# A change to a kernel

A Trainium2 kernel in Tile for eight cores. Each change is traced through the code before it is run; then its result is given, and at the end why.

## The inputs

From the reference program:

~~~python
D_MODEL = 1024
BATCH = 1
SEQ = 1024
DEPTH = 1
RMS_EPS = 1e-6
SSD_D_INNER = 2 * D_MODEL
SSD_HEADDIM = 64
SSD_N_HEADS = SSD_D_INNER // SSD_HEADDIM
SSD_N_GROUPS = 4
SSD_D_STATE = 128
SSD_CONV = 4
SSD_CHUNK = 128
SSD_CONV_DIM = SSD_D_INNER + 2 * SSD_N_GROUPS * SSD_D_STATE
MLSTM_N_HEADS = 4
MLSTM_D_V = 2 * D_MODEL
MLSTM_D_QK = D_MODEL
MLSTM_HEAD_V = MLSTM_D_V // MLSTM_N_HEADS
MLSTM_HEAD_QK = MLSTM_D_QK // MLSTM_N_HEADS
MLSTM_CONV = 4
MLSTM_CHUNK = 128
D_FF = -(-(8 * D_MODEL) // (3 * 256)) * 256
IN_SPLITS = (SSD_D_INNER,
             SSD_CONV_DIM,
             SSD_N_HEADS,
             2 * MLSTM_D_QK,
             MLSTM_D_V,
             MLSTM_D_V,
             2 * MLSTM_N_HEADS,
             2 * D_MODEL)
D_IN_PROJ = sum(IN_SPLITS)
kernel_name = "hybrid_ssd_mlstm_gated_adaln_block"
_first_inputs = setup_float32
_narrow_inputs = setup_float32
~~~

The reference program's inputs, by name, type and shape, before any split over the cores:

~~~text
x: bfloat16 [1, 1024, 1024]
c: bfloat16 [1, 1024]
w_ada: bfloat16 [1, 1024, 6144]
b_ada: bfloat16 [1, 6144]
w_in: bfloat16 [1, 1024, 13352]
ssd_conv_w: bfloat16 [1, 4, 3072]
ssd_conv_b: bfloat16 [1, 3072]
ssd_dt_bias: bfloat16 [1, 32]
ssd_a_log: bfloat16 [1, 32]
ssd_d: bfloat16 [1, 32]
ssd_norm_w: bfloat16 [1, 2048]
mlstm_conv_w: bfloat16 [1, 4, 2048]
mlstm_conv_b: bfloat16 [1, 2048]
mlstm_if_bias: bfloat16 [1, 8]
mlstm_norm_w: bfloat16 [1, 2048]
w_branch_ssd: bfloat16 [1, 2048, 1024]
w_branch_mlstm: bfloat16 [1, 2048, 1024]
w_out: bfloat16 [1, 1024, 1024]
w_ffn_in: bfloat16 [1, 1024, 5632]
w_ffn_out: bfloat16 [1, 2816, 1024]
final_norm_w: bfloat16 [1024]
~~~

## The kernel

This version passes the check below.

~~~python
import math
from contextlib import ExitStack
import concourse.bass as bass
import concourse.tile as tile
from concourse import mybir
from concourse.kernels.custom_comms import mesh
from concourse.replica_groups import get_cc_xor_peer_info
BF = mybir.dt.bfloat16
F32 = mybir.dt.float32
ALU = mybir.AluOpType
AF = mybir.ActivationFunctionType
ALL = [list(range(8))]
EPS = 1e-6
N1, N2, N3, N4 = 3, 10, 12, 12
ARENA = 176 * 1024
dt_bytes = {BF: 2, F32: 4}
LN16 = math.log(16.0)
C_Z, C_XS, C_B, C_C, C_DT = 0, 2048, 4096, 4608, 5120
C_Q, C_K, C_V, C_O, C_IF, C_G = 5152, 6176, 7200, 9248, 11296, 11304
def input_shard_spec():
    return {}
def kernel(tc, ins, outs):
    nc = tc.nc
    V, S, P, T = nc.vector, nc.scalar, nc.gpsimd, nc.tensor
    ds = bass.ds
    es = ExitStack()
    E = mybir.EngineType
    ENG = {E.PE, E.Activation, E.DVE, E.Pool}
    def route(arm, rank):
        info = get_cc_xor_peer_info(arm.logical, (arm.logical % 8) ^ rank, node_id_4=arm.node_id_4)
        return dict(pid=info.peer_pid, routing_id=info.peer_routing_id, dma_engine_mask=info.peer_dma_mask)
    def engines_between(arm, src, dst):
        base = arm.logical - arm.logical % 8
        info = get_cc_xor_peer_info(base + src, src ^ dst, node_id_4=arm.node_id_4)
        return bin(info.peer_dma_mask).count("1")
    es.enter_context(tc.manual_schedule(engines={E.SP}))
    man = tc.manual_schedule(engines=ENG)
    man.__enter__()
    pid = nc.sync.partition_id()
    const = es.enter_context(tc.sbuf_pool(name="const", bufs=1))
    mix2 = es.enter_context(tc.sbuf_pool(name="mix2", bufs=2))
    mix3 = es.enter_context(tc.sbuf_pool(name="mix3", bufs=3))
    arena = es.enter_context(tc.sbuf_pool(name="arena", bufs=1))
    pp = es.enter_context(tc.psum_pool(name="pp", bufs=3))
    ptr = es.enter_context(tc.psum_pool(name="ptr", bufs=2))
    psm = es.enter_context(tc.psum_pool(name="psm", bufs=3))
    held = {}
    def place(size, top=False):
        spans = sorted(held.values())
        edges = [(0, 0)] + spans + [(ARENA, ARENA)]
        holes = [(a[1], b[0]) for a, b in zip(edges, edges[1:]) if b[0] - a[1] >= size]
        if not holes:
            return None
        return holes[-1][1] - size if top else holes[0][0]
    def at(name, shape, dt, top=False):
        n = dt_bytes[dt]
        for d in shape[1:]:
            n *= d
        n = -(-n // 32) * 32
        off = place(n, top)
        assert off is not None, (name, n, sorted((v, k) for k, v in held.items()))
        held[name] = (off, off + n)
        return arena.tile(list(shape), dt, name=name, offset=off)
    def rel(*names):
        for name in names:
            del held[name]
    def mm(shape=(128, 512), dt=F32, name="mm"):
        return pp.tile(list(shape), dt, name="mm", tag="mm")
    def sm(shape=(128, 512), dt=F32):
        return psm.tile(list(shape), dt, name="sm", tag="sm")
    def trp(shape=(128, 8, 128), dt=BF):
        return ptr.tile(list(shape), dt, name="tr", tag="tr")
    w_in = ins["w_in"][0].rearrange("(k p) c -> p k c", p=128)
    w_ada = ins["w_ada"][0].rearrange("(k p) c -> p k c", p=128)
    crow8 = const.tile([8, 128], BF, name="crow8")
    nc.sync.dma_start(out=crow8[:], in_=ins["c"][0].rearrange("(k p) -> k p", p=128))
    wada1 = at("wada1", [128, 8, 256], BF)
    nc.sync.dma_start(out=wada1[:], in_=w_ada[:, :, ds(pid * 256, 256)])
    bada = at("bada", [1, 768], BF)
    nc.sync.dma_start(out=bada[:, 0:256], in_=ins["b_ada"][:, ds(pid * 256, 256)])
    x_sb = at("x_sb", [128, 8, 1024], BF)
    xv = ins["x"][0].rearrange("(c p) d -> p c d", p=128)
    for c in range(0, 8, 2):
        nc.sync.dma_start(out=x_sb[:, c:c + 2, :], in_=xv[:, c:c + 2, :])
    identf = const.tile([128, 128], F32, name="identf")
    P.memset(identf[:], 0.0)
    P.affine_select(out=identf[:], in_=identf[:], pattern=[[-1, 128]], compare_op=ALU.not_equal, fill=1.0, base=0, channel_multiplier=1)
    ident = const.tile([128, 128], BF, name="ident")
    V.tensor_copy(ident[:], identf[:])
    nhalf = const.tile([128, 8], F32, name="nhalf")
    P.memset(nhalf[:], -0.5)
    onesf = const.tile([128, 128], F32, name="onesf")
    P.memset(onesf[:], 1.0)
    ones = const.tile([128, 128], BF, name="ones")
    P.memset(ones[:], 1.0)
    triuf = const.tile([128, 128], F32, name="triuf")
    P.affine_select(out=triuf[:], in_=onesf[:], pattern=[[1, 128]], compare_op=ALU.is_ge, fill=0.0, base=0, channel_multiplier=-1)
    triu = const.tile([128, 128], BF, name="triu")
    V.tensor_copy(triu[:], triuf[:])
    strict = const.tile([128, 128], BF, name="strict")
    P.affine_select(out=strict[:], in_=onesf[:], pattern=[[-1, 128]], compare_op=ALU.is_ge, fill=0.0, base=-1, channel_multiplier=1)
    nl16 = const.tile([128, 1], F32, name="nl16")
    P.memset(nl16[:], -LN16)
    cps = trp((128, 8))
    T.transpose(cps[:], crow8[:], ident[0:8, 0:8])
    cact = const.tile([128, 8], BF, name="cact")
    S.activation(cact[:], cps[:], AF.Silu)
    m1 = sm((1, 256))
    for k in range(8):
        T.matmul(m1[:], lhsT=cact[:, k:k + 1], rhs=wada1[:, k, :], start=k == 0, stop=k == 7)
    mrow1 = at("mrow1", [1, 256], F32)
    V.tensor_add(mrow1[:], m1[:], bada[:, 0:256])
    mall1 = at("mall1", [8, 256], F32)
    mesh.tile_mesh_allgather_device(tc, mall1[:], mrow1[:], "R p f -> S (R p) f", replica_groups=ALL)
    gate = const.tile([1, 4], F32, name="gate")
    nc.sync.dma_start(out=gate[0:1, 0:1], in_=mrow1[0:1, 0:1])
    def load_w(name, segs, n):
        t = at(name, [128, 8, n], BF)
        o = 0
        for off, w in segs:
            nc.sync.dma_start(out=t[:, :, o:o + w], in_=w_in[:, :, ds(off, w)])
            o += w
        return t
    hd = pid // 2
    par = pid % 2
    wv6 = load_w("wv6", [(C_V + pid * 256, 256), (C_DT + pid * 4, 4), (C_IF + 4 + hd, 1), (C_IF + hd, 1)], 262)
    prow = const.tile([1, 16], BF, name="prow")
    nc.sync.dma_start(out=prow[:, 0:4], in_=ins["ssd_dt_bias"][:, ds(pid * 4, 4)])
    nc.sync.dma_start(out=prow[:, 4:5], in_=ins["mlstm_if_bias"][:, ds(4 + hd, 1)])
    nc.sync.dma_start(out=prow[:, 5:6], in_=ins["mlstm_if_bias"][:, ds(hd, 1)])
    nc.sync.dma_start(out=prow[:, 6:10], in_=ins["ssd_a_log"][:, ds(pid * 4, 4)])
    drow = const.tile([1, 4], BF, name="drow")
    nc.sync.dma_start(out=drow[:], in_=ins["ssd_d"][:, ds(pid * 4, 4)])
    wbc = load_w("wbc", [(C_B + par * 512 + hd * 128, 128)], 128)
    cw = at("cw", [5, 5, 128], BF)
    cwf = cw[:].rearrange("t b c -> t (b c)")
    for (wsrc, off, b0, n) in ((ins["mlstm_conv_w"][0], par * 1024 + hd * 256, 0, 256), (ins["ssd_conv_w"][0], pid * 256, 256, 256),
                               (ins["ssd_conv_w"][0], 2048 + par * 512 + hd * 128, 512, 128)):
        nc.sync.dma_start(out=cwf[0:4, b0:b0 + n], in_=wsrc[:, ds(off, n)])
    for (bsrc, off, b0, n) in ((ins["mlstm_conv_b"], par * 1024 + hd * 256, 0, 256), (ins["ssd_conv_b"], pid * 256, 256, 256),
                               (ins["ssd_conv_b"], 2048 + par * 512 + hd * 128, 512, 128)):
        nc.sync.dma_start(out=cwf[4:5, b0:b0 + n], in_=bsrc[:, ds(off, n)])
    wqk = load_w("wqk", [(C_Q + par * 1024 + hd * 256, 256)], 256)
    wxs = load_w("wxs", [(C_XS + pid * 256, 256)], 256)
    wada2 = at("wada2", [128, 8, 512], BF)
    nc.sync.dma_start(out=wada2[:], in_=w_ada[:, :, ds(2048 + pid * 512, 512)])
    nc.sync.dma_start(out=bada[:, 256:768], in_=ins["b_ada"][:, ds(2048 + pid * 512, 512)])
    fnrow = at("fnrow", [1, 1024], BF)
    nc.sync.dma_start(out=fnrow[:], in_=ins["final_norm_w"][:].unsqueeze(0))
    nrow = at("nrow", [32, 128], BF)
    nc.sync.dma_start(out=nrow[0:16, :], in_=ins["ssd_norm_w"][0].rearrange("(k p) -> k p", p=128))
    nc.sync.dma_start(out=nrow[16:32, :], in_=ins["mlstm_norm_w"][0].rearrange("(k p) -> k p", p=128))
    wzo = load_w("wzo", [(C_Z + pid * 256, 256), (C_O + pid * 256, 256)], 512)
    wg = load_w("wg", [(C_G + pid * 256, 256)], 256)
    xown = const.tile([128, 1024], BF, name="xown")
    nc.sync.dma_start(out=xown[:], in_=ins["x"][0, ds(pid * 128, 128), :])
    ssx = const.tile([128, 8], F32, name="ssx")
    rsx = const.tile([128, 8], F32, name="rsx")
    sqa = at("sqa", [128, 1024], BF)
    sqv = at("sqv", [128, 1024], BF)
    dgx = at("dgx", [128, 8, 128], BF)
    def stats(c, on_dve):
        if on_dve:
            V.scalar_tensor_tensor(sqv[:], x_sb[:, c, :], 1.0, x_sb[:, c, :], op0=ALU.mult, op1=ALU.mult, accum_out=ssx[:, c:c + 1])
        else:
            S.activation(sqa[:], x_sb[:, c, :], AF.Square, accum_out=ssx[:, c:c + 1])
    def rstd_x(hf):
        hs = slice(4 * hf, 4 * hf + 4)
        V.tensor_scalar(rsx[:, hs], ssx[:, hs], 1.0 / 1024, EPS, op0=ALU.mult, op1=ALU.add)
        P.tensor_tensor(rsx[:, hs], rsx[:, hs], nhalf[:, 0:4], op=ALU.pow)
    def diag_x(hf):
        for c in range(4 * hf, 4 * hf + 4):
            V.tensor_scalar(dgx[:, c, :], ident[:], rsx[:, c:c + 1], None, op0=ALU.mult)
    hT = [at("hT%d" % hf, [128, 8, 512], BF) for hf in range(2)]
    def x_t(hf, k):
        tp = mm((128, 4, 128)) if k % 2 else trp((128, 4, 128), F32)
        for j in range(4):
            T.matmul(tp[:, j, :], lhsT=x_sb[:, 4 * hf + j, k * 128:(k + 1) * 128], rhs=dgx[:, 4 * hf + j, :], start=True, stop=True)
        return tp[:].rearrange("p c t -> p (c t)")
    def x_evac(hf, k, tpf, on_dve):
        dst = hT[hf][:, k, :]
        if on_dve:
            V.tensor_scalar(dst, tpf, sc1[:, k:k + 1], sh1[:, k:k + 1], op0=ALU.mult, op1=ALU.add)
        else:
            S.activation(dst, tpf, AF.Identity, scale=sc1[:, k:k + 1], bias=sh1[:, k:k + 1])
    for c in range(4):
        stats(c, c % 2 == 1)
    rstd_x(0)
    diag_x(0)
    mps = sm((128, 2, 8))
    for j in range(2):
        T.transpose(mps[:, j, :], mall1[:, j * 128:(j + 1) * 128], identf[0:8, 0:8])
    sh1 = const.tile([128, 8], F32, name="sh1")
    V.tensor_copy(sh1[:].rearrange("p (r j) -> p j r", j=2), mps[:, :, 0:4])
    sc1 = const.tile([128, 8], F32, name="sc1")
    V.tensor_scalar(sc1[:].rearrange("p (r j) -> p j r", j=2), mps[:, :, 4:8], 1.0, None, op0=ALU.add)
    stats(4, False)
    stats(5, True)
    stats(6, False)
    for k in range(8):
        x_evac(0, k, x_t(0, k), k % 2 == 0)
        if k == 1:
            stats(7, False)
            rstd_x(1)
        if k == 4:
            diag_x(1)
    for k in range(8):
        x_evac(1, k, x_t(1, k), k % 2 == 0)
    pbc = sm((128, 16))
    T.matmul(pbc[:, 0:10], lhsT=ones[0:1, :], rhs=prow[:, 0:10], start=True, stop=True)
    par = const.tile([128, 16], F32, name="par")
    V.tensor_copy(par[:, 0:10], pbc[:, 0:10])
    dbc = sm((128, 4))
    T.matmul(dbc[:], lhsT=ones[0:1, :], rhs=drow[:], start=True, stop=True)
    dcol = const.tile([128, 4], F32, name="dcol")
    V.tensor_copy(dcol[:], dbc[:])
    rel("wada1", "x_sb", "mrow1", "mall1", "sqa", "sqv", "dgx")
    wbs = ins["w_branch_ssd"][0].rearrange("(k p) c -> p k c", p=128)
    wbm = ins["w_branch_mlstm"][0].rearrange("(k p) c -> p k c", p=128)
    wou = ins["w_out"][0].rearrange("(k p) c -> p k c", p=128)
    wfi = ins["w_ffn_in"][0].rearrange("(k p) c -> p k c", p=128)
    wfo = ins["w_ffn_out"][0].rearrange("(k p) c -> p k c", p=128)
    plan = [(wbs[:, 4 * i:4 * i + 4, :], 4, 1024) for i in range(4)]
    plan += [(wbm[:, 4 * i:4 * i + 4, :], 4, 1024) for i in range(4)]
    plan += [(wou[:, 4 * i:4 * i + 4, :], 4, 1024) for i in range(2)]
    for j in range(6):
        n = 512 if j < 5 else 256
        plan += [(wfi[:, :, j * 512:j * 512 + n], 8, n), (wfi[:, :, 2816 + j * 512:2816 + j * 512 + n], 8, n)]
    for q in range(6):
        nb = 4 if q < 5 else 2
        plan += [(wfo[:, 4 * q:4 * q + nb, :], nb, 1024)]
    wtiles = []
    done = [0]
    def pump(cap):
        while len(wtiles) < len(plan) and len(wtiles) - done[0] < cap:
            i = len(wtiles)
            src, a, b = plan[i]
            if place(a * b * 2, True) is None:
                return
            t = at("w%d" % i, [128, a, b], BF, True)
            nc.sync.dma_start(out=t[:], in_=src)
            wtiles.append(t)
    def used(n=1, cap=N4):
        for _ in range(n):
            rel("w%d" % done[0])
            done[0] += 1
        pump(cap)
    pump(N1)
    vext = [at("vext%d" % hf, [128, 4, 257], BF) for hf in range(2)]
    for t in vext:
        P.memset(t[:, :, 256:257], 1.0)
    raw6 = at("raw6", [128, 8, 6], F32)
    for c in range(8):
        ps = mm()
        for k in range(8):
            T.matmul(ps[:, 0:262], lhsT=hT[c // 4][:, k, c % 4 * 128:c % 4 * 128 + 128], rhs=wv6[:, k, :], start=k == 0, stop=k == 7)
        S.copy(vext[c // 4][:, c % 4, 0:256], ps[:, 0:256])
        V.tensor_tensor(raw6[:, c, :], ps[:, 256:262], par[:, 0:6], op=ALU.add)
    mine = at("mine", [128, 3, 1024], BF)
    pair = at("pair", [128, 2, 3, 1024], BF)
    xsT = at("xsT", [128, 2, 1024], BF)
    qT = [pair[:, 0, b, :] for b in range(2)]
    kT = [pair[:, 1, b, :] for b in range(2)]
    bT, cT = pair[:, 0, 2, :], pair[:, 1, 2, :]
    blocks = [(wbc, 0, 4, mine[:, 2, :]), (wqk, 0, 0, mine[:, 0, :]), (wqk, 1, 1, mine[:, 1, :]),
              (wxs, 0, 2, xsT[:, 0, :]), (wxs, 1, 3, xsT[:, 1, :])]
    cwc = const.tile([128, 5, 6], F32, name="cwc")
    dgc = at("dgc", [128, 5, 4, 128], BF)
    pres = [at("pre%d" % i, [128, 1028], BF) for i in range(5)]
    for t in pres:
        P.memset(t[:, 0:4], 0.0)
    nwc = const.tile([128, 32], F32, name="nwc")
    diagd = const.tile([128, 2, 128], BF, name="diagd")
    def conv_params():
        cwp = trp((128, 5, 6))
        for b in range(5):
            T.transpose(cwp[:, b, 0:5], cw[:, b, :], ident[0:5, 0:5])
        V.tensor_copy(cwc[:, :, 0:5], cwp[:, :, 0:5])
        for (_, _, ci, _) in blocks:
            P.affine_select(out=dgc[:, ci], in_=cwc[:, ci, 0:4].unsqueeze(2).broadcast_to([128, 4, 128]),
                            pattern=[[0, 4], [1, 128]], compare_op=ALU.is_equal, fill=0.0, base=0, channel_multiplier=-1)
        P.affine_select(out=diagd[:].rearrange("p b (j e) -> p (b j) e", e=64), in_=dcol[:].unsqueeze(2).broadcast_to([128, 4, 64]),
                        pattern=[[0, 2], [64, 2], [1, 64]], compare_op=ALU.is_equal, fill=0.0, base=0, channel_multiplier=-1)
    def proj_block(i):
        wt, bi, ci, dst = blocks[i]
        pre = pres[i]
        for hf in range(2):
            ps = mm()
            for k in range(8):
                T.matmul(ps[:], lhsT=wt[:, k, bi * 128:(bi + 1) * 128], rhs=hT[hf][:, k, :], start=k == 0, stop=k == 7)
            V.tensor_copy(pre[:, 4 + hf * 512:4 + (hf + 1) * 512], ps[:])
    def conv_dve(i):
        wt, bi, ci, dst = blocks[i]
        pre = pres[i]
        acc = at("acc%d" % i, [128, 1024], BF)
        tmp = at("tmp%d" % i, [128, 1024], BF)
        V.tensor_scalar(acc[:], pre[:, 4:1028], cwc[:, ci, 3:4], cwc[:, ci, 4:5], op0=ALU.mult, op1=ALU.add)
        V.tensor_scalar(tmp[:], pre[:, 2:1026], cwc[:, ci, 1:2], None, op0=ALU.mult)
        V.tensor_add(acc[:], acc[:], tmp[:])
        V.scalar_tensor_tensor(acc[:], pre[:, 3:1027], cwc[:, ci, 2:3], acc[:], op0=ALU.mult, op1=ALU.add)
        V.scalar_tensor_tensor(acc[:], pre[:, 1:1025], cwc[:, ci, 0:1], acc[:], op0=ALU.mult, op1=ALU.add)
        S.activation(dst, acc[:], AF.Silu)
    def conv_block(i):
        wt, bi, ci, dst = blocks[i]
        pre = pres[i]
        for hf in range(2):
            ps = trp((128, 512), F32)
            for s in range(4):
                T.matmul(ps[:], lhsT=dgc[:, ci, s, :], rhs=pre[:, 1 + s + hf * 512:513 + s + hf * 512], start=s == 0, stop=s == 3)
            S.activation(dst[:, hf * 512:(hf + 1) * 512], ps[:], AF.Silu, bias=cwc[:, ci, 4:5])
    A = TOT = None
    coef = const.tile([128, 5], F32, name="coef")
    V.memset(coef[:, 4:5], -1.0)
    ab = at("ab", [128, 8, 5], F32)
    sp5 = at("sp5", [128, 8, 5], F32)
    l5 = at("l5", [128, 8, 5], F32)
    cum = at("cum", [128, 2, 8, 5], F32)
    A, TOT = cum[:, 0], cum[:, 1]
    dec = at("dec", [128, 8, 4], F32)
    expA = at("expA", [128, 8, 4], F32)
    expT = at("expT", [128, 8, 4], F32)
    lft = at("lft", [128, 8], F32)
    z8 = at("z8", [128, 8], F32)
    bg = at("bg", [128, 8], F32)
    u = at("u", [128, 8], F32)
    mrow = at("mrow", [1, 1024], F32)
    mc = at("mc", [128, 8], F32)
    mend = at("mend", [128, 9], F32)
    dtm = at("dtm", [128, 8, 128], BF)
    wib = at("wib", [128, 8, 128], BF)
    wst = at("wst", [128, 8], F32)
    spc = at("spc", [128, 8], F32)
    emt = at("emt", [128, 8], F32)
    gma = [at("gma%d" % hf, [128, 4, 4, 128], BF) for hf in range(2)]
    vw = [at("vw%d" % hf, [128, 4, 257], BF) for hf in range(2)]
    V.memset(z8[:], 0.0)
    V.memset(mend[:, 0:1], 0.0)
    def gs1():
        S.activation(coef[:, 0:4], par[:, 6:10], AF.Exp)
        V.tensor_scalar(coef[:, 0:4], coef[:, 0:4], -1.0, None, op0=ALU.mult)
        t5 = raw6[:, :, 0:5]
        V.tensor_scalar(raw6[:, :, 4:5], raw6[:, :, 4:5], -1.0, None, op0=ALU.mult)
        V.scalar_tensor_tensor(ab[:], t5, -1.0, t5, op0=ALU.mult, op1=ALU.max)
        S.activation(ab[:], ab[:], AF.Exp, scale=-1.0)
        S.activation(ab[:], ab[:], AF.Ln, bias=1.0)
        V.scalar_tensor_tensor(sp5[:], t5, 0.0, ab[:], op0=ALU.max, op1=ALU.add)
        V.tensor_tensor(l5[:], sp5[:], coef[:].unsqueeze(1).broadcast_to([128, 8, 5]), op=ALU.mult)
    def gs2():
        cps2 = sm((128, 80))
        l5f = l5[:].rearrange("p c h -> p (c h)")
        T.matmul(cps2[:, 0:40], lhsT=triuf[:], rhs=l5f, start=True, stop=True)
        T.matmul(cps2[:, 40:80], lhsT=onesf[:], rhs=l5f, start=True, stop=True)
        V.tensor_copy(cum[:].rearrange("p a c h -> p (a c h)"), cps2[:])
        V.tensor_copy(lft[:], TOT[:, :, 4])
        V.tensor_tensor_scan(bg[:], lft[:], z8[:], 0.0, op0=ALU.add, op1=ALU.add)
        V.tensor_sub(bg[:], bg[:], lft[:])
        V.tensor_add(bg[:], bg[:], A[:, :, 4])
        V.tensor_sub(u[:], raw6[:, :, 5], bg[:])
        V.tensor_sub(dec[:], TOT[:, :, 0:4], A[:, :, 0:4])
        S.activation(dec[:], dec[:], AF.Exp)
        V.tensor_mul(dec[:], dec[:], sp5[:, :, 0:4])
        S.activation(expA[:], A[:, :, 0:4], AF.Exp)
        S.activation(expT[:], TOT[:, :, 0:4], AF.Exp)
    def gs_dr():
        for c in range(8):
            P.affine_select(out=gma[c // 4][:, c % 4], in_=l5[:, c, 0:4].unsqueeze(2).broadcast_to([128, 4, 128]),
                            pattern=[[0, 4], [1, 128]], compare_op=ALU.is_ge, fill=0.0, base=0, channel_multiplier=-1)
    def gs_dm(cs):
        for c in cs:
            gmf = gma[c // 4][:, c % 4].rearrange("p h l -> p (h l)")
            dm = sm()
            T.matmul(dm[:], lhsT=strict[:], rhs=gmf, start=True, stop=True)
            S.activation(gmf, dm[:], AF.Exp)
    def gs3():
        for hf in range(2):
            up = sm((1, 512))
            for j in range(4):
                T.transpose(up[:, j * 128:(j + 1) * 128], u[:, hf * 4 + j:hf * 4 + j + 1], identf[:])
            V.tensor_tensor_scan(mrow[:, hf * 512:(hf + 1) * 512], up[:], z8[0:1, 0:1].broadcast_to([1, 512]),
                                 0.0 if hf == 0 else mrow[:, 511:512], op0=ALU.max, op1=ALU.max)
    def gs4():
        mcp = sm((128, 8))
        for c in range(8):
            T.matmul(mcp[:, c:c + 1], lhsT=mrow[:, c * 128:(c + 1) * 128], rhs=onesf[0:1, 0:1], start=True, stop=True)
        V.tensor_copy(mc[:], mcp[:])
        for hf in range(2):
            mb = sm((128, 4, 128))
            T.matmul(mb[:].rearrange("p a b -> p (a b)"), lhsT=onesf[0:1, :], rhs=mrow[:, hf * 512:(hf + 1) * 512], start=True, stop=True)
            dtf = at("dtf%d" % hf, [128, 4, 128], F32)
            V.tensor_copy(mend[:, 1 + hf * 4:5 + hf * 4], mb[:, :, 127])
            for j in range(4):
                c = hf * 4 + j
                V.tensor_scalar(dtf[:, j, :], mb[:, j, :], u[:, c:c + 1], 0.0, op0=ALU.subtract, op1=ALU.max)
                S.activation(wib[:, c, :], mb[:, j, :], AF.Exp, scale=-1.0, bias=mend[:, c:c + 1])
            S.activation(dtm[:, hf * 4:hf * 4 + 4, :], dtf[:], AF.Exp, scale=-1.0, bias=nl16[:])
        P.affine_select(out=dtm[:], in_=dtm[:], pattern=[[0, 8], [1, 128]], compare_op=ALU.is_ge, fill=0.0, base=0, channel_multiplier=-1)
        V.tensor_sub(wst[:], u[:], mend[:, 1:9])
        S.activation(wst[:], wst[:], AF.Exp, bias=nl16[:])
        V.tensor_sub(spc[:], mend[:, 0:8], mend[:, 1:9])
        S.activation(spc[:], spc[:], AF.Exp)
        V.tensor_add(emt[:], bg[:], mc[:])
        S.activation(emt[:], emt[:], AF.Exp, scale=-1.0)
        for c in range(7):
            V.tensor_scalar(vw[c // 4][:, c % 4, :], vext[c // 4][:, c % 4, :], wst[:, c:c + 1], None, op0=ALU.mult)
    mall2 = at("mall2", [8, 512], F32)
    sh2 = const.tile([128, 8], F32, name="sh2")
    sc2 = const.tile([128, 8], F32, name="sc2")
    gbc = at("gbc", [128, 3, 1024], BF)
    def mod2a():
        m2 = sm((1, 512))
        for k in range(8):
            T.matmul(m2[:], lhsT=cact[:, k:k + 1], rhs=wada2[:, k, :], start=k == 0, stop=k == 7)
        mrow2 = at("mrow2", [1, 512], F32)
        V.tensor_add(mrow2[:], m2[:], bada[:, 256:768])
        mesh.tile_mesh_allgather_device(tc, mall2[:], mrow2[:], "R p f -> S (R p) f", replica_groups=ALL)
    def mod2b():
        mps2 = sm((128, 4, 8))
        for j in range(4):
            T.transpose(mps2[:, j, :], mall2[:, j * 128:(j + 1) * 128], identf[0:8, 0:8])
        V.tensor_copy(sh2[:].rearrange("p (r j) -> p j r", j=4), mps2[:, :, 2:4])
        V.tensor_scalar(sc2[:].rearrange("p (r j) -> p j r", j=4), mps2[:, :, 4:6], 1.0, None, op0=ALU.add)
        nps = sm((128, 32), BF)
        T.transpose(nps[:], nrow[:], ident[0:32, 0:32])
        V.tensor_copy(nwc[:, 0:16], nps[:, 0:16])
        V.tensor_scalar(nwc[:, 16:32], nps[:, 16:32], 0.5, None, op0=ALU.mult)
        gb = at("gb", [8, 512], BF)
        V.tensor_copy(gb[:], mall2[:])
        for i in range(2):
            for hf in range(2):
                ps = sm()
                r = (0, 6)[i] + hf
                T.matmul(ps[:], lhsT=ident[0:8, r:r + 1].broadcast_to([8, 128]), rhs=gb[:], start=True, stop=True)
                S.activation(gbc[:, i, hf * 512:(hf + 1) * 512], ps[:], AF.Copy, scale=(0.5, 1.0)[i])
        for hf in range(2):
            ps = sm()
            T.matmul(ps[:], lhsT=ones[0:1, :], rhs=fnrow[:, hf * 512:(hf + 1) * 512], start=True, stop=True)
            S.copy(gbc[:, 2, hf * 512:(hf + 1) * 512], ps[:])
    cbm = at("cbm", [128, 8, 128], BF)
    def cb_all():
        for hf in range(2):
            cb = sm((128, 4, 128))
            for j in range(4):
                c = hf * 4 + j
                T.matmul(cb[:, j, :], lhsT=bT[:, c * 128:(c + 1) * 128], rhs=cT[:, c * 128:(c + 1) * 128], start=True, stop=True)
            V.tensor_tensor(cbm[:, hf * 4:hf * 4 + 4, :], cb[:], triu[:].unsqueeze(1).broadcast_to([128, 4, 128]), op=ALU.mult)
    def exchange():
        with tc.collective(replica_groups=ALL, shared_outs=[pair[:]], sems=1, stream="pair") as cc:
            for arm in tc.SwitchCoreId([E.Pool]):
                r = arm.logical % 8
                for to in (r ^ 1, r):
                    cc.remote_dma(pair[:, r % 2], mine[:], remote_sem=cc.sems[0], **route(arm, to))
                n = engines_between(arm, r ^ 1, r) + engines_between(arm, r, r)
                cc.wait_inc(cc.sems[0], n, acquire=[pair[:]])
    gs1()
    gs_dr()
    proj_block(0)
    conv_params()
    gs2()
    proj_block(1)
    gs3()
    gs_dm(range(8))
    gs4()
    proj_block(2)
    proj_block(3)
    conv_block(0)
    conv_block(1)
    conv_block(2)
    rel("dtf0", "dtf1", "mrow")
    conv_dve(3)
    proj_block(4)
    exchange()
    mod2a()
    conv_dve(4)
    man.__exit__(None, None, None)
    cb_all()
    qs = at("qs", [128, 2, 8, 128], BF)
    for b in range(2):
        V.tensor_mul(qs[:, b].rearrange("p c l -> p (c l)"), qT[b], wib[:].rearrange("p c l -> p (c l)"))
    rel("wib", "dgc", "pre0", "pre1", "pre2", "pre3", "pre4", "mine", "wv6", "wbc", "wxs", "wqk", "cw")
    rel("acc3", "tmp3", "acc4", "tmp4", "bada", "wada2", "mrow2")
    ysend = at("ysend", [128, 8, 258], BF)
    gsend = at("gsend", [128, 8, 256], BF)
    msend = at("msend", [128, 8, 258], BF)
    hst = at("hst", [128, 256], F32)
    hstb = at("hstb", [128, 256], BF)
    cst = at("cst", [128, 2, 257], F32)
    cstb = at("cstb", [128, 2, 257], BF)
    st = {}
    print("MAP", sorted((v[0]//1024, (v[1]-v[0])/1024, k) for k, v in held.items() if v[1]-v[0]>900)); pump(N2); print(len(wtiles))
    def stage0(c):
        cs = slice(c * 128, (c + 1) * 128)
        zo = mm()
        for k in range(8):
            T.matmul(zo[:], lhsT=hT[c // 4][:, k, c % 4 * 128:c % 4 * 128 + 128], rhs=wzo[:, k, :], start=k == 0, stop=k == 7)
        zs = mix2.tile([128, 256], BF, name="zs")
        S.activation(zs[:], zo[:, 0:256], AF.Silu)
        to = mix3.tile([128, 256], BF, name="to")
        S.activation(to[:], zo[:, 256:512], AF.Tanh, scale=0.5)
        tp = trp()
        T.transpose(tp[:, 0, :], xsT[:, 0, cs], ident[:])
        T.transpose(tp[:, 1, :], xsT[:, 1, cs], ident[:])
        T.transpose(tp[:, 2, :], bT[:, cs], ident[:])
        T.transpose(tp[:, 3, :], kT[0][:, cs], ident[:])
        T.transpose(tp[:, 4, :], kT[1][:, cs], ident[:])
        bk = mix3.tile([128, 5, 128], BF, name="bk")
        S.copy(bk[:], tp[:, 0:5, :])
        xv = bk[:, 0:2, :].rearrange("p b (h e) -> p (b h) e", e=64)
        xdt = mix2.tile([128, 4, 64], BF, name="xdt")
        P.tensor_tensor(xdt[:], xv, sp5[:, c, 0:4].unsqueeze(2).broadcast_to([128, 4, 64]), op=ALU.mult)
        xd = mix2.tile([128, 4, 64], BF, name="xd")
        P.tensor_tensor(xd[:], xv, dec[:, c, :].unsqueeze(2).broadcast_to([128, 4, 64]), op=ALU.mult)
        gm = mix2.tile([128, 4, 128], BF, name="gm")
        V.tensor_tensor(gm[:], gma[c // 4][:, c % 4], cbm[:, c, :].unsqueeze(1).broadcast_to([128, 4, 128]), op=ALU.mult)
        st[c] = (zs, to, bk, xdt, xd, gm)
    def ssd(c):
        cs = slice(c * 128, (c + 1) * 128)
        zs, to, bk, xdt, xd, gm = st[c]
        yd = sm((128, 512))
        for b in range(2):
            T.matmul(yd[:, b * 128:(b + 1) * 128], lhsT=xsT[:, b, cs], rhs=diagd[:, b, :], start=b == 0, stop=False, skip_group_check=True)
        for h in range(4):
            T.matmul(yd[:, h * 64:(h + 1) * 64], lhsT=gm[:, h, :], rhs=xdt[:, h, :], start=False, stop=h == 3, skip_group_check=True)
        y1 = mix2.tile([128, 256], BF, name="y1")
        if c > 0:
            T.matmul(yd[:, 256:512], lhsT=cT[:, cs], rhs=hstb[:], start=False, stop=True, skip_group_check=True)
        if c < 7:
            sn = sm((128, 256))
            T.matmul(sn[:], lhsT=bk[:, 2, :], rhs=xd[:].rearrange("p h e -> p (h e)"), start=True, stop=True)
            if c == 0:
                V.tensor_copy(hst[:], sn[:])
            else:
                hsc = mix2.tile([128, 256], F32, name="hsc")
                P.tensor_tensor(hsc[:].rearrange("p (h e) -> p h e", e=64), hst[:].rearrange("p (h e) -> p h e", e=64),
                                expT[:, c, :].unsqueeze(2).broadcast_to([128, 4, 64]), op=ALU.mult)
                V.tensor_tensor(hst[:], hsc[:], sn[:], op=ALU.add)
            S.copy(hstb[:], hst[:])
        if c > 0:
            yo = mix2.tile([128, 4, 64], F32, name="yo")
            V.tensor_tensor(yo[:], yd[:, 256:512].rearrange("p (h e) -> p h e", e=64), expA[:, c, :].unsqueeze(2).broadcast_to([128, 4, 64]), op=ALU.mult)
            V.tensor_tensor(y1[:], yd[:, 0:256], yo[:].rearrange("p h e -> p (h e)"), op=ALU.add)
        else:
            V.tensor_copy(y1[:], yd[:, 0:256])
        V.tensor_mul(ysend[:, c, 0:256], y1[:], zs[:])
        sqo = mix2.tile([128, 256], BF, name="sq", tag="sq")
        S.activation(sqo[:], ysend[:, c, 0:256], AF.Square, accum_out=ysend[:, c, 256:258].bitcast(F32))
    def mlstm(c):
        cs = slice(c * 128, (c + 1) * 128)
        zs, to, bk, xdt, xd, gm = st.pop(c)
        stp = sm((128, 128))
        for b in range(2):
            T.matmul(stp[:], lhsT=kT[b][:, cs], rhs=qT[b][:, cs], start=b == 0, stop=b == 1)
        pst = mix2.tile([128, 128], BF, name="pst")
        V.tensor_tensor(pst[:], stp[:], dtm[:, c, :], op=ALU.mult)
        cns = []
        if c < 7:
            for b in range(2):
                cn = sm((128, 257))
                T.matmul(cn[:], lhsT=bk[:, 3 + b, :], rhs=vw[c // 4][:, c % 4, :], start=True, stop=True)
                cns.append(cn)
        nm = mm((128, 257))
        T.matmul(nm[:], lhsT=pst[:], rhs=vext[c // 4][:, c % 4, :], start=True, stop=c == 0)
        if c > 0:
            for b in range(2):
                T.matmul(nm[:], lhsT=qs[:, b, c, :], rhs=cstb[:, b, :], start=False, stop=b == 1)
        for b, cn in enumerate(cns):
            if c == 0:
                V.tensor_copy(cst[:, b, :], cn[:])
            else:
                V.scalar_tensor_tensor(cst[:, b, :], cst[:, b, :], spc[:, c:c + 1], cn[:], op0=ALU.mult, op1=ALU.add)
        if c < 7:
            S.copy(cstb[:], cst[:])
        rd = mix2.tile([128, 1], F32, name="rd")
        V.tensor_scalar(rd[:], nm[:, 256:257], -1.0, emt[:, c:c + 1], op0=ALU.mult, op1=ALU.max)
        V.tensor_scalar(rd[:], nm[:, 256:257], rd[:], None, op0=ALU.max)
        V.reciprocal(rd[:], rd[:])
        hn = mix2.tile([128, 256], BF, name="hn")
        S.activation(hn[:], nm[:, 0:256], AF.Copy, scale=rd[:])
        sqm = mix2.tile([128, 256], BF, name="sq", tag="sq")
        S.activation(sqm[:], hn[:], AF.Square, accum_out=msend[:, c, 256:258].bitcast(F32))
        V.scalar_tensor_tensor(msend[:, c, 0:256], to[:], 1.0, hn[:], op0=ALU.add, op1=ALU.mult)
    def gates(c2):
        ps = mm()
        for j in range(2):
            c = c2 * 2 + j
            for k in range(8):
                T.matmul(ps[:, j * 256:(j + 1) * 256], lhsT=hT[c // 4][:, k, c % 4 * 128:c % 4 * 128 + 128], rhs=wg[:, k, :],
                         start=(k == 0 and j == 0), stop=k == 7, skip_group_check=True)
        S.activation(gsend[:, 2 * c2:2 * c2 + 2, :], ps[:].rearrange("p (a b) -> p a b", a=2), AF.Tanh, scale=0.5)
    I32 = mybir.dt.int32
    yrec = mrec = grec = None
    for i in range(10):
        if i < 8:
            stage0(i)
        if 1 <= i < 9:
            ssd(i - 1)
            if i == 8:
                mesh.tile_mesh_alltoall_device(tc, yrec[:].bitcast(I32), ysend[:].bitcast(I32), replica_groups=ALL)
        if i in (3, 4, 8, 9):
            gates({3: 0, 4: 1, 8: 2, 9: 3}[i])
        if i == 9:
            mod2b()
            mesh.tile_mesh_alltoall_device(tc, grec[:], gsend[:], replica_groups=ALL)
        if i >= 2:
            mlstm(i - 2)
        if i == 5:
            rel("hT0", "gma0", "vext0", "vw0")
            yrec = at("yrec", [128, 8, 258], BF)
            grec = at("grec", [128, 8, 256], BF)
            mrec = at("mrec", [128, 8, 258], BF)
            pump(N3)
    mesh.tile_mesh_alltoall_device(tc, mrec[:].bitcast(I32), msend[:].bitcast(I32), replica_groups=ALL)
    nc.sync.dma_start(out=gate[0:1, 1:2], in_=mrec[0:1, 0, 256:258].bitcast(F32))
    rel("fnrow", "nrow", "mall2", "gb")
    rel("hT1", "wzo", "wg", "gma1", "cbm", "xsT", "ysend", "gsend")
    rel("vext1", "pair", "dtm", "vw1", "qs", "msend", "hst", "hstb", "cst", "cstb")
    pump(N4)
    man = tc.manual_schedule(engines=ENG)
    man.__enter__()
    s1 = at("s1", [128, 1], F32)
    V.tensor_reduce(s1[:], yrec[:, :, 256:258].bitcast(F32).rearrange("p r o -> p (r o)"), axis=mybir.AxisListType.X, op=ALU.add)
    V.tensor_scalar(s1[:], s1[:], 1.0 / 2048, EPS, op0=ALU.mult, op1=ALU.add)
    P.tensor_tensor(s1[:], s1[:], nhalf[:, 0:1], op=ALU.pow)
    yT = at("yT", [128, 16, 128], BF)
    mT = at("mT", [128, 16, 128], BF)
    def to_chan(dst, rec, ncol):
        for q in range(4):
            tp = trp((128, 4, 128))
            for j in range(4):
                b = q * 4 + j
                T.transpose(tp[:, j, :], rec[:, b // 2, (b % 2) * 128:(b % 2) * 128 + 128], ident[:])
            V.tensor_tensor(dst[:, q * 4:q * 4 + 4, :], tp[:], nwc[:, ncol + q * 4:ncol + q * 4 + 4].unsqueeze(2).broadcast_to([128, 4, 128]), op=ALU.mult)
    to_chan(yT, yrec, 0)
    os_ = [mm(), mm()]
    for b in range(16):
        for hf in range(2):
            T.matmul(os_[hf][:], lhsT=yT[:, b, :], rhs=wtiles[b // 4][:, b % 4, hf * 512:(hf + 1) * 512], start=b == 0, stop=b == 15)
        if b % 4 == 3:
            used()
    s4 = at("s4", [128, 4], F32)
    V.tensor_reduce(s4[:], mrec[:, :, 256:258].bitcast(F32).rearrange("p (h r) o -> p h (r o)", r=2), axis=mybir.AxisListType.X, op=ALU.add)
    V.tensor_scalar(s4[:], s4[:], 1.0 / 512, EPS, op0=ALU.mult, op1=ALU.add)
    P.tensor_tensor(s4[:], s4[:], nhalf[:, 0:4], op=ALU.pow)
    for h in range(4):
        V.tensor_scalar(mrec[:, 2 * h:2 * h + 2, 0:256], mrec[:, 2 * h:2 * h + 2, 0:256], s4[:, h:h + 1], None, op0=ALU.mult)
    to_chan(mT, mrec, 16)
    gp = at("gp", [128, 8, 256], BF)
    V.tensor_scalar(gp[:], grec[:], 1.0, None, op0=ALU.add)
    grf = gp[:].rearrange("p r f -> p (r f)")
    mg1 = at("mg1", [128, 1024], BF)
    for hf in range(2):
        hs = slice(hf * 512, (hf + 1) * 512)
        V.scalar_tensor_tensor(mg1[:, hs], os_[hf][:], s1[:], grf[:, hs], op0=ALU.mult, op1=ALU.mult)
    mg2 = at("mg2", [128, 1024], BF)
    mgT = at("mgT", [128, 8, 128], BF)
    om = [mm(), mm()]
    for hf in range(2):
        for b in range(16):
            T.matmul(om[hf][:], lhsT=mT[:, b, :], rhs=wtiles[4 + b // 4][:, b % 4, hf * 512:(hf + 1) * 512], start=b == 0, stop=b == 15)
        hs = slice(hf * 512, (hf + 1) * 512)
        V.tensor_tensor(mg2[:, hs], om[hf][:], grf[:, 1024 + hf * 512:1024 + (hf + 1) * 512], op=ALU.mult)
        V.tensor_add(mg2[:, hs], mg2[:, hs], mg1[:, hs])
    rel('yT', 'mg1')
    used(4)
    x1 = at("x1", [128, 1024], F32)
    ow = [mm(), sm()]
    def mg_t(hf):
        tp = trp((128, 4, 128))
        for j in range(4):
            T.transpose(tp[:, j, :], mg2[:, hf * 512 + j * 128:hf * 512 + (j + 1) * 128], ident[:])
        S.copy(mgT[:, hf * 4:hf * 4 + 4, :], tp[:])
    mg_t(0)
    for hf in range(2):
        for b in range(4):
            T.matmul(ow[hf][:], lhsT=mgT[:, b, :], rhs=wtiles[8][:, b, hf * 512:(hf + 1) * 512], start=b == 0, stop=False)
    used()
    mg_t(1)
    ss2 = at("ss2", [128, 2], F32)
    junk = at("junk", [128, 1024], BF)
    x1b = at("x1b", [128, 1024], BF)
    for hf in range(2):
        hs = slice(hf * 512, (hf + 1) * 512)
        for b in range(4, 8):
            T.matmul(ow[hf][:], lhsT=mgT[:, b, :], rhs=wtiles[9][:, b - 4, hf * 512:(hf + 1) * 512], start=False, stop=b == 7)
        xg = at("xg%d" % hf, [128, 512], F32)
        V.tensor_tensor(xg[:], ow[hf][:], gbc[:, 0, hs], op=ALU.mult)
        V.tensor_add(x1b[:, hs], xg[:], xown[:, hs])
        S.activation(junk[:, hs], x1b[:, hs], AF.Square, accum_out=ss2[:, hf:hf + 1])
        P.tensor_tensor(x1[:, hs], xg[:], xown[:, hs], op=ALU.add)
    used()
    def rstd_of(ss, name):
        r = at(name, [128, 1], F32)
        V.tensor_add(r[:], ss[:, 0:1], ss[:, 1:2])
        V.tensor_scalar(r[:], r[:], 1.0 / 1024, EPS, op0=ALU.mult, op1=ALU.add)
        P.tensor_tensor(r[:], r[:], nhalf[:, 0:1], op=ALU.pow)
        return r
    r2 = rstd_of(ss2, "r2")
    dg2 = at("dg2", [128, 128], BF)
    V.tensor_scalar(dg2[:], ident[:], r2[:], None, op0=ALU.mult)
    og = at("og", [128, 7, 1024], BF)
    P.memset(og[:], 0.0)
    h2T = at("h2T", [128, 8, 128], BF)
    for hf in range(2):
        tp = trp((128, 4, 128), F32)
        for j in range(4):
            k = hf * 4 + j
            T.matmul(tp[:, j, :], lhsT=x1b[:, k * 128:(k + 1) * 128], rhs=dg2[:], start=True, stop=True)
        for j in range(4):
            k = hf * 4 + j
            if j % 2 == 0:
                V.tensor_scalar(h2T[:, k, :], tp[:, j, :], sc2[:, k:k + 1], sh2[:, k:k + 1], op0=ALU.mult, op1=ALU.add)
            else:
                S.activation(h2T[:, k, :], tp[:, j, :], AF.Identity, scale=sc2[:, k:k + 1], bias=sh2[:, k:k + 1])
    act = at("act", [128, 2816], BF)
    actT = at("actT", [128, 22, 128], BF)
    def act_t(j):
        nb = 4 if j < 5 else 2
        tp = trp((128, 4, 128))
        for b in range(nb):
            T.transpose(tp[:, b, :], act[:, j * 512 + b * 128:j * 512 + (b + 1) * 128], ident[:])
        S.copy(actT[:, j * 4:j * 4 + nb, :], tp[:, 0:nb, :])
    for j in range(6):
        n = 512 if j < 5 else 256
        wg_t, wu_t = wtiles[10 + 2 * j], wtiles[11 + 2 * j]
        pg, pu = mm(), sm()
        for k in range(8):
            T.matmul(pg[:, 0:n], lhsT=h2T[:, k, :], rhs=wg_t[:, k, :], start=k == 0, stop=k == 7)
        used()
        for k in range(8):
            T.matmul(pu[:, 0:n], lhsT=h2T[:, k, :], rhs=wu_t[:, k, :], start=k == 0, stop=k == 7)
        used()
        js = slice(j * 512, j * 512 + n)
        tg = mix2.tile([128, 512], BF, name="tgf", tag="tgf")
        S.activation(tg[:, 0:n], pg[:, 0:n], AF.Silu)
        V.tensor_tensor(act[:, js], tg[:, 0:n], pu[:, 0:n], op=ALU.mult)
        if j > 0:
            act_t(j - 1)
    of = [mm(), mm()]
    ss3 = at("ss3", [128, 2], F32)
    for hf in range(2):
        hs = slice(hf * 512, (hf + 1) * 512)
        for i in range(22):
            if hf == 0 and i == 16:
                act_t(5)
            T.matmul(of[hf][:], lhsT=actT[:, i, :], rhs=wtiles[22 + i // 4][:, i % 4, hs], start=i == 0, stop=i == 21)
        x2 = at("x2_%d" % hf, [128, 512], F32)
        V.tensor_tensor(x2[:], of[hf][:], gbc[:, 1, hs], op=ALU.mult)
        V.tensor_add(x1[:, hs], x1[:, hs], x2[:])
        S.activation(junk[:, hs], x1[:, hs], AF.Square, accum_out=ss3[:, hf:hf + 1])
    used(6)
    rel("act", "actT", "h2T", "x1b", "mgT", "mg2", "gp", "mT", "xg0", "xg1")
    r3 = rstd_of(ss3, "r3")
    xo = at("xo", [128, 1024], BF)
    V.scalar_tensor_tensor(xo[:], x1[:], r3[:], gbc[:, 2, :], op0=ALU.mult, op1=ALU.mult)
    with tc.collective(replica_groups=ALL, shared_outs=[og[:]], sems=1) as cc:
        for arm in tc.SwitchCoreId([E.Pool]):
            r = arm.logical % 8
            if r:
                cc.remote_dma(og[:, r - 1, :], xo[:], remote_sem=cc.sems[0], **route(arm, 0))
            else:
                cc.wait_entry_barrier(synchronizes=[])
                cc.wait_inc(cc.sems[0], sum(engines_between(arm, q, 0) for q in range(1, 8)), acquire=[og[:]])
    nc.sync.dma_start(out=outs[0][0, 0:128, :], in_=xo[:])
    nc.sync.dma_start(out=outs[0][0, 128:1024, :].rearrange("(r p) d -> p r d", p=128), in_=og[:])
    man.__exit__(None, None, None)
    es.close()
~~~

## The check

Each version is built for the chip and then run in the instruction-level simulator with its race detector on. The run must end, and the outputs must be finite and agree with the reference within bounds. A version can fail by a data race, a semaphore race, a deadlock, NaN or inf, wrong values, a read of memory that it has not written, or a refusal by the build. The simulator fills memory that was never written with NaN and refuses most reads of bytes that still belong to an earlier tile. Tile gives a tile its slot at its first write; tiles of one tag take their slots in the order in which the code first writes them, while other ready work may be reordered; a deadlock over slots is found when the kernel is built. The race detector takes semaphore waits and drains, with what follows from them, as order. Queue order serves between TensorE's matmuls and transposes, except in the row-tile case below; on another engine it does not order a compute instruction's write after an earlier compute instruction's read, whatever the distance. It also counts as data races, when nothing orders them, two engines on one PSUM bank and 32-partition quadrant, reads included; two matmuls from different row tiles of one tiling mode into one bank and quadrant; and two Pool instructions in which different Q7 cores both read or both write the same 16 partitions, the cores being counted from each operand's start partition. A wait on an engine's compute instruction covers its earlier compute instructions. Most reads of SBUF or PSUM bytes last written under another tensor's name are refused, padding included.

## Change 1, to the kernel above

~~~diff
--- before.py
+++ after.py
@@ -11,7 +11,7 @@
 AF = mybir.ActivationFunctionType
 ALL = [list(range(8))]
 EPS = 1e-6
-N1, N2, N3, N4 = 3, 10, 12, 12
+N1, N2, N3, N4 = 3, 20, 20, 13
 ARENA = 176 * 1024
 dt_bytes = {BF: 2, F32: 4}
 LN16 = math.log(16.0)
@@ -57,10 +57,15 @@
         for d in shape[1:]:
             n *= d
         n = -(-n // 32) * 32
-        off = place(n, top)
+        off = held.pop("=" + name)[0] if "=" + name in held else place(n, top)
         assert off is not None, (name, n, sorted((v, k) for k, v in held.items()))
         held[name] = (off, off + n)
         return arena.tile(list(shape), dt, name=name, offset=off)
+    def reserve(*sizes):
+        for name, n in sizes:
+            n = -(-n // 32) * 32
+            off = place(n)
+            held["=" + name] = (off, off + n)
     def rel(*names):
         for name in names:
             del held[name]
@@ -82,6 +87,13 @@
     xv = ins["x"][0].rearrange("(c p) d -> p c d", p=128)
     for c in range(0, 8, 2):
         nc.sync.dma_start(out=x_sb[:, c:c + 2, :], in_=xv[:, c:c + 2, :])
+    for name, n in (("sqa", 2048), ("sqv", 2048), ("dgx", 2048), ("mrow1", 1024), ("mall1", 1024)):
+        reserve((name, n))
+    reserve(("hT0", 8192), ("gma0", 4096), ("vext0", 2056), ("vw0", 2056), ("hT1", 8192), ("wzo", 8192), ("wg", 4096),
+            ("gma1", 4096), ("vext1", 2056), ("vw1", 2056), ("dtm", 2048), ("pair", 12288), ("xsT", 4096),
+            ("raw6", 192), ("sp5", 160), ("l5", 160), ("cum", 320), ("dec", 128), ("expA", 128), ("expT", 128),
+            ("fnrow", 2048), ("nrow", 256), ("mall2", 2048), ("gb", 1024), ("bg", 32), ("u", 32), ("mc", 32), ("mend", 36),
+            ("wst", 32), ("spc", 32), ("emt", 32), ("lft", 32), ("z8", 32), ("ab", 160))
     identf = const.tile([128, 128], F32, name="identf")
     P.memset(identf[:], 0.0)
     P.affine_select(out=identf[:], in_=identf[:], pattern=[[-1, 128]], compare_op=ALU.not_equal, fill=1.0, base=0, channel_multiplier=1)
@@ -405,7 +417,6 @@
     mall2 = at("mall2", [8, 512], F32)
     sh2 = const.tile([128, 8], F32, name="sh2")
     sc2 = const.tile([128, 8], F32, name="sc2")
-    gbc = at("gbc", [128, 3, 1024], BF)
     def mod2a():
         m2 = sm((1, 512))
         for k in range(8):
@@ -414,6 +425,7 @@
         V.tensor_add(mrow2[:], m2[:], bada[:, 256:768])
         mesh.tile_mesh_allgather_device(tc, mall2[:], mrow2[:], "R p f -> S (R p) f", replica_groups=ALL)
     def mod2b():
+        gbc = at("gbc", [128, 3, 1024], BF)
         mps2 = sm((128, 4, 8))
         for j in range(4):
             T.transpose(mps2[:, j, :], mall2[:, j * 128:(j + 1) * 128], identf[0:8, 0:8])
@@ -435,6 +447,7 @@
             ps = sm()
             T.matmul(ps[:], lhsT=ones[0:1, :], rhs=fnrow[:, hf * 512:(hf + 1) * 512], start=True, stop=True)
             S.copy(gbc[:, 2, hf * 512:(hf + 1) * 512], ps[:])
+        return gbc
     cbm = at("cbm", [128, 8, 128], BF)
     def cb_all():
         for hf in range(2):
@@ -451,6 +464,15 @@
                     cc.remote_dma(pair[:, r % 2], mine[:], remote_sem=cc.sems[0], **route(arm, to))
                 n = engines_between(arm, r ^ 1, r) + engines_between(arm, r, r)
                 cc.wait_inc(cc.sems[0], n, acquire=[pair[:]])
+    def gates(c2):
+        ps = mm()
+        for j in range(2):
+            c = c2 * 2 + j
+            for k in range(8):
+                T.matmul(ps[:, j * 256:(j + 1) * 256], lhsT=hT[c // 4][:, k, c % 4 * 128:c % 4 * 128 + 128], rhs=wg[:, k, :],
+                         start=(k == 0 and j == 0), stop=k == 7, skip_group_check=True)
+        S.activation(gsend[:, 2 * c2:2 * c2 + 2, :], ps[:].rearrange("p (a b) -> p a b", a=2), AF.Tanh, scale=0.5)
+    gsend = at("gsend", [128, 8, 256], BF)
     gs1()
     gs_dr()
     proj_block(0)
@@ -458,35 +480,37 @@
     gs2()
     proj_block(1)
     gs3()
+    gates(0)
     gs_dm(range(8))
+    conv_dve(0)
     gs4()
     proj_block(2)
     proj_block(3)
-    conv_block(0)
     conv_block(1)
     conv_block(2)
     rel("dtf0", "dtf1", "mrow")
     conv_dve(3)
     proj_block(4)
     exchange()
+    conv_block(4)
+    man.__exit__(None, None, None)
     mod2a()
-    conv_dve(4)
-    man.__exit__(None, None, None)
     cb_all()
     qs = at("qs", [128, 2, 8, 128], BF)
-    for b in range(2):
-        V.tensor_mul(qs[:, b].rearrange("p c l -> p (c l)"), qT[b], wib[:].rearrange("p c l -> p (c l)"))
-    rel("wib", "dgc", "pre0", "pre1", "pre2", "pre3", "pre4", "mine", "wv6", "wbc", "wxs", "wqk", "cw")
-    rel("acc3", "tmp3", "acc4", "tmp4", "bada", "wada2", "mrow2")
+    def scale_q():
+        for b in range(2):
+            V.tensor_mul(qs[:, b].rearrange("p c l -> p (c l)"), qT[b], wib[:].rearrange("p c l -> p (c l)"))
+        rel("wib")
+    rel("dgc", "pre0", "pre1", "pre2", "pre3", "pre4", "mine", "wv6", "wbc", "wxs", "wqk", "cw")
+    rel("acc0", "tmp0", "acc3", "tmp3", "bada", "wada2", "mrow2")
     ysend = at("ysend", [128, 8, 258], BF)
-    gsend = at("gsend", [128, 8, 256], BF)
     msend = at("msend", [128, 8, 258], BF)
     hst = at("hst", [128, 256], F32)
     hstb = at("hstb", [128, 256], BF)
     cst = at("cst", [128, 2, 257], F32)
     cstb = at("cstb", [128, 2, 257], BF)
     st = {}
-    print("MAP", sorted((v[0]//1024, (v[1]-v[0])/1024, k) for k, v in held.items() if v[1]-v[0]>900)); pump(N2); print(len(wtiles))
+    pump(N2)
     def stage0(c):
         cs = slice(c * 128, (c + 1) * 128)
         zo = mm()
@@ -578,14 +602,6 @@
         sqm = mix2.tile([128, 256], BF, name="sq", tag="sq")
         S.activation(sqm[:], hn[:], AF.Square, accum_out=msend[:, c, 256:258].bitcast(F32))
         V.scalar_tensor_tensor(msend[:, c, 0:256], to[:], 1.0, hn[:], op0=ALU.add, op1=ALU.mult)
-    def gates(c2):
-        ps = mm()
-        for j in range(2):
-            c = c2 * 2 + j
-            for k in range(8):
-                T.matmul(ps[:, j * 256:(j + 1) * 256], lhsT=hT[c // 4][:, k, c % 4 * 128:c % 4 * 128 + 128], rhs=wg[:, k, :],
-                         start=(k == 0 and j == 0), stop=k == 7, skip_group_check=True)
-        S.activation(gsend[:, 2 * c2:2 * c2 + 2, :], ps[:].rearrange("p (a b) -> p a b", a=2), AF.Tanh, scale=0.5)
     I32 = mybir.dt.int32
     yrec = mrec = grec = None
     for i in range(10):
@@ -593,13 +609,12 @@
             stage0(i)
         if 1 <= i < 9:
             ssd(i - 1)
+            if i == 1:
+                scale_q()
             if i == 8:
                 mesh.tile_mesh_alltoall_device(tc, yrec[:].bitcast(I32), ysend[:].bitcast(I32), replica_groups=ALL)
-        if i in (3, 4, 8, 9):
-            gates({3: 0, 4: 1, 8: 2, 9: 3}[i])
-        if i == 9:
-            mod2b()
-            mesh.tile_mesh_alltoall_device(tc, grec[:], gsend[:], replica_groups=ALL)
+        if i in (3, 8):
+            gates({3: 1, 8: 2}[i])
         if i >= 2:
             mlstm(i - 2)
         if i == 5:
@@ -609,10 +624,18 @@
             mrec = at("mrec", [128, 8, 258], BF)
             pump(N3)
     mesh.tile_mesh_alltoall_device(tc, mrec[:].bitcast(I32), msend[:].bitcast(I32), replica_groups=ALL)
+    gates(3)
+    mesh.tile_mesh_alltoall_device(tc, grec[:], gsend[:], replica_groups=ALL)
+    rel("gma1", "xsT", "ysend")
+    gbc = mod2b()
     nc.sync.dma_start(out=gate[0:1, 1:2], in_=mrec[0:1, 0, 256:258].bitcast(F32))
     rel("fnrow", "nrow", "mall2", "gb")
-    rel("hT1", "wzo", "wg", "gma1", "cbm", "xsT", "ysend", "gsend")
+    rel("raw6", "sp5", "l5", "cum", "dec", "expA", "expT", "bg", "u", "mc", "mend", "wst", "spc", "emt", "lft", "z8", "ab")
+    rel("hT1", "wzo", "wg", "cbm", "gsend")
     rel("vext1", "pair", "dtm", "vw1", "qs", "msend", "hst", "hstb", "cst", "cstb")
+    reserve(("yT", 4096), ("mT", 4096), ("gp", 4096), ("mg1", 2048), ("mg2", 2048), ("mgT", 2048), ("x1", 4096), ("x1b", 2048),
+            ("xg0", 2048), ("xg1", 2048), ("junk", 2048), ("h2T", 2048), ("act", 5632), ("actT", 5632), ("xo", 2048), ("x2_0", 2048),
+            ("x2_1", 2048), ("s1", 32), ("s4", 32), ("ss2", 32), ("r2", 32), ("dg2", 256), ("ss3", 32), ("r3", 32))
     pump(N4)
     man = tc.manual_schedule(engines=ENG)
     man.__enter__()
@@ -659,8 +682,10 @@
         hs = slice(hf * 512, (hf + 1) * 512)
         V.tensor_tensor(mg2[:, hs], om[hf][:], grf[:, 1024 + hf * 512:1024 + (hf + 1) * 512], op=ALU.mult)
         V.tensor_add(mg2[:, hs], mg2[:, hs], mg1[:, hs])
-    rel('yT', 'mg1')
-    used(4)
+    rel("yT", "mT", "gp", "mg1")
+    used(4, 0)
+    og = at("og", [128, 7, 1024], BF)
+    pump(N4)
     x1 = at("x1", [128, 1024], F32)
     ow = [mm(), sm()]
     def mg_t(hf):
@@ -696,7 +721,6 @@
     r2 = rstd_of(ss2, "r2")
     dg2 = at("dg2", [128, 128], BF)
     V.tensor_scalar(dg2[:], ident[:], r2[:], None, op0=ALU.mult)
-    og = at("og", [128, 7, 1024], BF)
     P.memset(og[:], 0.0)
     h2T = at("h2T", [128, 8, 128], BF)
     for hf in range(2):
@@ -747,7 +771,7 @@
         V.tensor_add(x1[:, hs], x1[:, hs], x2[:])
         S.activation(junk[:, hs], x1[:, hs], AF.Square, accum_out=ss3[:, hf:hf + 1])
     used(6)
-    rel("act", "actT", "h2T", "x1b", "mgT", "mg2", "gp", "mT", "xg0", "xg1")
+    rel("act", "actT", "h2T", "x1b", "mgT", "mg2", "xg0", "xg1")
     r3 = rstd_of(ss3, "r3")
     xo = at("xo", [128, 1024], BF)
     V.scalar_tensor_tensor(xo[:], x1[:], r3[:], gbc[:, 2, :], op0=ALU.mult, op1=ALU.mult)
~~~

### Trace

1. Hunks in order.
- `N1, N2, N3, N4 = 3, 20, 20, 13`: caps on weight tiles in flight.
- `at` takes an offset held under `"=" + name`; new `reserve` fills such entries.
- Reservations after the `x_sb` loads for `sqa`…`mall1`, then `hT0`…`ab`.
- `gbc` is created in `mod2b`, which returns it.
- `gates` and `gsend` move up; `gates(0)` runs after `gs3()`.
- Block 0 goes to `conv_dve`, block 4 to `conv_block`.
- `mod2a()` now follows `man.__exit__`.
- `scale_q` moves to `i == 1`; the `rel` lists change; the print goes.
- `gates(1)`, `gates(2)` run at i = 3, 8; `gates(3)`, the `grec` exchange and `mod2b` follow the loop.
- Late reservations; `og` is placed after `used(4, 0)`.

2. Do reserved sizes match the tiles? `hT` is 8·512·2 = 8192, `gma` 4096, `vext` 2056 padded to 2080, `pair` 12288, `cum` 320, `mend` 36 padded to 64. The late ones also match: `act` 5632, `actT` 22·128·2 = 5632, `x1` 4096, `xg0` 2048. `at` records its own padded n, equal to the reservation in every case, so no overlap comes from a size mismatch.

3. Can `place(n)` return None inside `reserve`? The first total is `wada1` 4096 + `bada` 1536 + `x_sb` 16384 + 8192 = 30208, then 16448 (to `vw0`), 28736 (to `vw1`), 18432 (to `xsT`) and 7072 of small tiles. That ends at 100896 of 180224. `wv6`, `wbc`, `cw`, `wqk`, `wxs`, `wada2` add 23904, to 124800. No None.

4. First phase. The rel frees 0–4096 and 5632–30208. `pump(3)` puts w0 at 172032, w1 at 163840, w2 at 155648. `mine` gets 5632–11776, `dgc` ends at 16896, `pre0` sits at 0 and the other four end at 25216. `mrow` takes 25216–29312, `wib` 124800, `cbm` 126848, `gsend` 128896–132992, `acc0`/`tmp0` end at 137088, `dtf0`/`dtf1` at 141184. `acc3`/`tmp3` take `mrow`'s bytes, `mrow2` 137088, `qs` 139136–143232. Everything lies below w2.

5. Second phase. After the rels, `ysend`, `msend`, `hst`, `hstb`, `cst`, `cstb` fill 0–12928. `pump(20)` finds w3 at 147456, w4 at 116608, w5 at 108416, w6 at 22016, w7 at 13824, then no 8192 hole: eight tiles. At i = 5 the freed 30208–46656 takes `yrec`, `grec`, `mrec`, ending at 42560; the pump adds nothing. `gbc` (6144) goes to 100896–107040. It fits.

6. Late phase. `yT`, `mT`, `gp` end at 12288. `mg1` needs 2048 and the hole to 13824 has 1536, so it goes to 42560. The row from `mg2` to `x2_1` ends at 80448, and the small tiles sit in 12288–12736. `pump(13)` gives w8 139264, w9 131072, w10 92704, w11 84512. The w0–w3 slots then take w12–w15.
At `og`, holes are 0–12288 and 12736–30208 (w6, w7 freed); the second has 17472 ≥ 14336, so `og` is 12736–27072. The pump then gives w16 122880, w17 114688, w18 4096. Freeing w8 brings w19, w20 (4096, at 110592) and w21 (at 0); freeing w9 brings w22. Releases of w10 onward bring w23–w27 before `wtiles[22 + i // 4]` is read.

7. Does `og` overwrite live data? Its bytes were w6 and w7, read by the `om` matmuls written before it, plus `cst`/`cstb` from the loop. The first write is `P.memset(og[:], 0.0)`, and Tile tracks those readers. The memset covers all seven rows before the final read.

8. Are `mT` and `gp` dead at the earlier rel? `mT` is read only by `om`, `gp` only through `grf` in `mg1` and `mg2`; both loops precede. The last rel no longer names them, so no KeyError. `ysend`, `gma1`, `xsT` left the second list too.

9. Is `gates(0)` fed? It reads `hT[0]` columns 0–255 and `wg`, whose DMA was issued early on the SP queue, and writes `gsend[:, 0:2]`. The four calls give c = 0–1, 2–3, 4–5, 6–7; `hT0` is released at i = 5, after `gates(1)` at i = 3. All eight rows of `gsend` precede the exchange.

10. Manual queue order around it: PE runs the `u` transposes, the gates matmuls, then `dm`; ScalarE runs the Tanh, then the `dm` exps. The `mm` slot is freed by that Tanh, whose earlier queue entries need only `gs2` values. No cycle shows there. `conv_dve(0)` on VectorE reads `pre0` and `cwc`, both written earlier, and ends in `S.activation(dst, acc[:], AF.Silu)` into `mine[:, 2, :]`; `exchange` comes later.

11. `conv_block(4)` uses ci = 3. `conv_params` fills `dgc[:, ci]` for all five blocks, and its output `xsT[:, 1, :]` is complete in two halves. Its `trp` F32 tile is 2 KiB, one bank, evacuated by ScalarE.

12. Is `qs` read before it is written? `scale_q()` is traced at i = 1, before `mlstm(0)`, and `if c > 0` first reads `qs` in `mlstm(1)` at i = 3. `wib` is released only inside `scale_q`.

13. Could `mod2a` outside the manual block deadlock? Its `sm` tile is first written before `cb_all`'s; the add frees it and needs `wada2` and `bada`. w4 covers 116608–124800, exactly `wada2`, so its DMA waits for these matmuls, which need nothing later on SP. The allgather's inner instructions are not printed; the mesh exchanges in the loop and after it also run outside the manual block.

14. Collective order is now `yrec`, `mrec`, `grec`, the same on each core. The gate DMA reads `mrec`. w9 at 131072 overlaps the end of `gsend`, a local source tracked as a read; no printed line makes the `grec` exchange depend on w9. `yT` and `mT` fall on `ysend`/`msend` bytes in the same way. How the mesh helper waits for its own sends is left out.

15. `mod2b`: `gb` takes its reserved bytes, `mall2`, `nrow` and `fnrow` are held until after it, and `gbc` is assigned in the kernel scope before its last-phase readers. Its six half-row copies write all three rows.

16. Weighing: sizes, lifetimes, slot orders and first writers all close. The riskiest new access is `og` laid over w6/w7, closed by the `om` loop and `used(4, 0)` preceding it with Tile's tracked readers. What remains is the unseen mesh code around the moved allgather and the reordered exchanges. The forecast is that it passes.

Verdict before the run: it passes the check (chance of passing: 77 in 100).

### Result

The version passed the check.

## Why change 1 passed

A near version read memory that it had not written, or went out of bounds:

~~~text
concourse.bass_interp.WorkerFailure: Worker process crashed during simulation: 1 (exit code 1), 2 (exit code 1), 3 (exit code 1), 5 (exit code 1), 6 (exit code 1), 7 (exit code 1)
Worker 1 raised RuntimeError: Attempt to read data for sbuf tensor gsend_2375 (id: 103) accessed memory that's potentially conflicting with
- bada_125 (line 63, id: 8)
(The other workers' errors are in this exception's `raised`, and on stderr.)
~~~

From that version to this one (the hunks that bear on the fault; 4 others are left out):

~~~diff
--- before.py
+++ after.py
@@ -505,5 +505,4 @@
     rel("acc0", "tmp0", "acc3", "tmp3", "bada", "wada2", "mrow2")
     ysend = at("ysend", [128, 8, 258], BF)
-    gsend = at("gsend", [128, 8, 256], BF)
     msend = at("msend", [128, 8, 258], BF)
     hst = at("hst", [128, 256], F32)
~~~

The easiest place to break was the early `gates(0)`. It runs inside the first manual block and fills rows 0 and 1 of `gsend`; `gates(1)`, `gates(2)` and `gates(3)` fill rows 2 to 7 later, and only then does the all-to-all read all eight. That holds because `gsend = at("gsend", [128, 8, 256], BF)` stands once, before `gs1()`, so all four calls write one tile.

The near version also kept the old `gsend = at(...)` after `ysend`. `gates` looks the name up when called, so rows 0 and 1 went into the first tile and rows 2 to 7 into a second.

By recount, the second tile follows `ysend` (0–4128) at 4128–8224. Its rows 0 and 1, bytes 4128–5152 and never written under the new name, lie in the released `bada` (4096–5632). The message names exactly this pair, `gsend_2375` and `bada_125`; the reading instruction, likely the exchange into `grec`, is not named. The second `at` also overwrote `held["gsend"]`, so the first tile's span counted as free.

Deleting that line is what bears on the message. The deciding rule, that most reads of bytes last written under another tensor's name are refused, comes from the check and shows in the message.

On a chip. No chip run of this version is shown, and a pass in the simulator leaves that open.

The trace in hindsight. The forecast was right. Step 9 decided it: four calls cover rows 0 to 7 of `gsend` before the exchange. It did not say outright that the tile is allocated only once, which is where the near version broke; step 16 ranked `og` as riskier instead.

One step is false. Step 7 says `og` lies on "`cst`/`cstb` from the loop"; `cst` spans 9792–11872 and `og` starts at 12736, so only `cstb` (11872–12928) is touched. The other offsets recount correctly.

Steps 13, 14 and 16 rest on mesh code left out. The pass settles, for the simulator, their doubts about the moved allgather, the exchange order, and `w9`, `yT` and `mT` reusing source bytes.

To carry over. When a producer call is moved ahead of the place where its buffer was allocated, check that the old allocation is gone: a second one under the same name splits the writes between two tiles, and the later whole-tile read meets unwritten bytes.
